# Input-projection panels 4 to 15 moved to split float32r products with GpSimd low parts, conformer convolution sums moved into PSUM, recurrence gates on three banks

A Trainium2 kernel in raw Bass, reviewed for correctness before it was run.

## The reference

~~~python
import jax, jax.numpy as jnp
from jax import lax
import numpy as np
D_MODEL = 1024
BATCH = 1
SEQ = 256
DEPTH = 1
D_RNN = D_MODEL
N_RNN_BLOCKS = 8
RNN_BLOCK = D_RNN // N_RNN_BLOCKS
RNN_CONV_W = 4
LRU_C = 8.0
D_CONF = D_MODEL
CONF_CONV_W = 31
N_GROUPS = 4
EXPERTS_PER_GROUP = 8
N_EXPERTS = N_GROUPS * EXPERTS_PER_GROUP
TOP_K_IN_GROUP = 2
D_EXPERT = 256
RMS_EPS = 1e-6
LN_EPS = 1e-5
SPLITS = (D_RNN, 2 * D_RNN, 2 * D_RNN + D_CONF, 2 * D_RNN + 2 * D_CONF,
          2 * D_RNN + 2 * D_CONF + D_MODEL)
D_IN_PROJ = 2 * D_RNN + 2 * D_CONF + 2 * D_MODEL
kernel_name = "hawk_conformer_hmoe_block"
def rms_norm(x, g):
    xf = x.astype(jnp.float32)
    y = xf * lax.rsqrt(jnp.mean(xf * xf, axis=-1, keepdims=True) + RMS_EPS)
    return (y * g.astype(jnp.float32)).astype(x.dtype)
def layer_norm(x, g, b):
    xf = x.astype(jnp.float32)
    mu = jnp.mean(xf, axis=-1, keepdims=True)
    var = jnp.mean(jnp.square(xf - mu), axis=-1, keepdims=True)
    y = (xf - mu) * lax.rsqrt(var + LN_EPS)
    return (y * g.astype(jnp.float32) + b.astype(jnp.float32)).astype(x.dtype)
def causal_depthwise_conv(x, w, b):
    k, c = w.shape
    out = lax.conv_general_dilated(
        x, w[:, None, :].astype(x.dtype), window_strides=(1,), padding=[(k - 1, 0)],
        dimension_numbers=("NWC", "WIO", "NWC"), feature_group_count=c)
    return out + b.astype(x.dtype)
def block_diag_linear(x, w, b):
    bsz, s, _ = x.shape
    xh = x.reshape(bsz, s, N_RNN_BLOCKS, RNN_BLOCK)
    y = jnp.einsum("bshi,hij->bshj", xh, w.astype(x.dtype)) + b.astype(x.dtype)
    return y.reshape(bsz, s, N_RNN_BLOCKS * RNN_BLOCK)
def rg_lru(x, w_r, b_r, w_i, b_i, a_param):
    r = jax.nn.sigmoid(block_diag_linear(x, w_r, b_r).astype(jnp.float32))
    i = jax.nn.sigmoid(block_diag_linear(x, w_i, b_i).astype(jnp.float32))
    log_a = LRU_C * r * jax.nn.log_sigmoid(a_param.astype(jnp.float32))
    a = jnp.exp(log_a)
    bx = jnp.sqrt(-jnp.expm1(2.0 * log_a)) * (i * x.astype(jnp.float32))
    def combine(left, right):
        a_l, b_l = left
        a_r, b_r = right
        return a_l * a_r, a_r * b_l + b_r
    _, h = lax.associative_scan(combine, (a, bx), axis=1)
    return h.astype(x.dtype)
def token_mixer(u, w_in, rnn_conv_w, rnn_conv_b, lru_w_r, lru_b_r, lru_w_i, lru_b_i,
                lru_a_param, w_rnn_out, conf_conv_w, conf_conv_b, conf_ln_g, conf_ln_b,
                w_conf_out, w_out):
    z = u @ w_in.astype(u.dtype)
    u_rnn, u_gelu, c_val, c_gate, z_ga, z_gb = jnp.split(z, list(SPLITS), axis=-1)
    h = rg_lru(causal_depthwise_conv(u_rnn, rnn_conv_w, rnn_conv_b),
               lru_w_r, lru_b_r, lru_w_i, lru_b_i, lru_a_param)
    y_a = (h * jax.nn.gelu(u_gelu)) @ w_rnn_out.astype(u.dtype)
    c = c_val * jax.nn.sigmoid(c_gate)
    c = causal_depthwise_conv(c, conf_conv_w, conf_conv_b)
    c = jax.nn.silu(layer_norm(c, conf_ln_g, conf_ln_b))
    y_b = c @ w_conf_out.astype(u.dtype)
    mixed = jax.nn.sigmoid(z_ga) * y_a + jax.nn.sigmoid(z_gb) * y_b
    return mixed @ w_out.astype(u.dtype)
def hierarchical_moe(u, w_group_router, b_group_router, w_expert_router, b_expert_router,
                     w_gate, w_up, w_down):
    bsz, s, d = u.shape
    t = u.reshape(bsz * s, d)
    n_tok = t.shape[0]
    g_logits = (t @ w_group_router.astype(t.dtype)).astype(jnp.float32) + b_group_router.astype(jnp.float32)
    g_probs = jax.nn.softmax(g_logits, axis=-1)
    g_val, g_idx = lax.top_k(g_probs, 1)
    e_logits = (t @ w_expert_router.astype(t.dtype)).astype(jnp.float32) + b_expert_router.astype(jnp.float32)
    e_logits = e_logits.reshape(n_tok, N_GROUPS, EXPERTS_PER_GROUP)
    g_onehot = jax.nn.one_hot(g_idx[:, 0], N_GROUPS, dtype=jnp.float32)
    sel_logits = jnp.einsum("tge,tg->te", e_logits, g_onehot)
    in_probs = jax.nn.softmax(sel_logits, axis=-1)
    e_val, e_idx = lax.top_k(in_probs, TOP_K_IN_GROUP)
    e_val = e_val / jnp.sum(e_val, axis=-1, keepdims=True)
    weights = g_val * e_val
    expert_id = g_idx * EXPERTS_PER_GROUP + e_idx
    combine = jnp.einsum("tk,tke->te", weights,
                         jax.nn.one_hot(expert_id, N_EXPERTS, dtype=jnp.float32)).astype(t.dtype)
    out = jnp.zeros_like(t)
    for e in range(N_EXPERTS):
        hid = jax.nn.silu(t @ w_gate[e].astype(t.dtype)) * (t @ w_up[e].astype(t.dtype))
        out = out + combine[:, e:e + 1] * (hid @ w_down[e].astype(t.dtype))
    return out.reshape(bsz, s, d)
def setup_inputs(seed: int = 0) -> dict:
    key = jax.random.key(seed)
    ks = jax.random.split(key, 24)
    f32 = jnp.float32
    L = DEPTH
    def nrm(k, shape, scale):
        return jax.random.normal(k, shape, f32) * scale
    a0 = jax.random.uniform(ks[6], (L, D_RNN), f32, 0.9, 0.999)
    return {
        "x": jax.random.normal(ks[0], (BATCH, SEQ, D_MODEL), f32),
        "g_mix": 1.0 + nrm(ks[1], (L, D_MODEL), 0.01),
        "w_in": nrm(ks[2], (L, D_MODEL, D_IN_PROJ), D_MODEL ** -0.5),
        "rnn_conv_w": nrm(ks[3], (L, RNN_CONV_W, D_RNN), RNN_CONV_W ** -0.5),
        "rnn_conv_b": nrm(ks[4], (L, D_RNN), 0.01),
        "lru_w_r": nrm(ks[5], (L, N_RNN_BLOCKS, RNN_BLOCK, RNN_BLOCK), RNN_BLOCK ** -0.5),
        "lru_b_r": nrm(ks[7], (L, N_RNN_BLOCKS, RNN_BLOCK), 0.01),
        "lru_w_i": nrm(ks[8], (L, N_RNN_BLOCKS, RNN_BLOCK, RNN_BLOCK), RNN_BLOCK ** -0.5),
        "lru_b_i": nrm(ks[9], (L, N_RNN_BLOCKS, RNN_BLOCK), 0.01),
        "lru_a_param": jnp.log(a0) - jnp.log1p(-a0),
        "w_rnn_out": nrm(ks[10], (L, D_RNN, D_MODEL), D_RNN ** -0.5),
        "conf_conv_w": nrm(ks[11], (L, CONF_CONV_W, D_CONF), CONF_CONV_W ** -0.5),
        "conf_conv_b": nrm(ks[12], (L, D_CONF), 0.01),
        "conf_ln_g": 1.0 + nrm(ks[13], (L, D_CONF), 0.01),
        "conf_ln_b": nrm(ks[14], (L, D_CONF), 0.01),
        "w_conf_out": nrm(ks[15], (L, D_CONF, D_MODEL), D_CONF ** -0.5),
        "w_out": nrm(ks[16], (L, D_MODEL, D_MODEL), D_MODEL ** -0.5),
        "g_ffn": 1.0 + nrm(ks[17], (L, D_MODEL), 0.01),
        "w_group_router": nrm(ks[18], (L, D_MODEL, N_GROUPS), D_MODEL ** -0.5),
        "b_group_router": nrm(ks[19], (L, N_GROUPS), 0.01),
        "w_expert_router": nrm(ks[20], (L, D_MODEL, N_EXPERTS), D_MODEL ** -0.5),
        "b_expert_router": nrm(ks[21], (L, N_EXPERTS), 0.01),
        "w_gate": nrm(ks[22], (L, N_EXPERTS, D_MODEL, D_EXPERT), D_MODEL ** -0.5),
        "w_up": nrm(ks[23], (L, N_EXPERTS, D_MODEL, D_EXPERT), D_MODEL ** -0.5),
        "w_down": nrm(jax.random.fold_in(key, 99), (L, N_EXPERTS, D_EXPERT, D_MODEL), D_EXPERT ** -0.5),
        "g_final": 1.0 + nrm(jax.random.fold_in(key, 100), (D_MODEL,), 0.01),
    }
def reference(x, g_mix, w_in, rnn_conv_w, rnn_conv_b, lru_w_r, lru_b_r, lru_w_i, lru_b_i,
              lru_a_param, w_rnn_out, conf_conv_w, conf_conv_b, conf_ln_g, conf_ln_b,
              w_conf_out, w_out, g_ffn, w_group_router, b_group_router, w_expert_router,
              b_expert_router, w_gate, w_up, w_down, g_final):
    h = x
    for l in range(DEPTH):
        h = h + token_mixer(rms_norm(h, g_mix[l]), w_in[l], rnn_conv_w[l], rnn_conv_b[l],
                            lru_w_r[l], lru_b_r[l], lru_w_i[l], lru_b_i[l], lru_a_param[l],
                            w_rnn_out[l], conf_conv_w[l], conf_conv_b[l], conf_ln_g[l],
                            conf_ln_b[l], w_conf_out[l], w_out[l])
        h = h + hierarchical_moe(rms_norm(h, g_ffn[l]), w_group_router[l], b_group_router[l],
                                 w_expert_router[l], b_expert_router[l], w_gate[l], w_up[l],
                                 w_down[l])
    return rms_norm(h, g_final)
_drawn_inputs = setup_inputs
def setup_inputs(seed=0):
    import zlib
    import numpy as np
    out = dict(_drawn_inputs(seed))
    spreads = {}
    factors = {'g_mix': 12.03,
     'rnn_conv_b': 8.801,
     'lru_b_r': 36.98,
     'lru_b_i': 29.551,
     'conf_ln_g': 200.0,
     'conf_ln_b': 200.0,
     'b_group_router': 21.568,
     'b_expert_router': 64.0,
     'g_final': 181.31,
     'conf_conv_b': 8.0,
     'g_ffn': 8.0}
    for name, (base, spread) in spreads.items():
        noise = np.random.default_rng([zlib.crc32(name.encode()), seed]).standard_normal(out[name].shape)
        drawn = base * np.exp(spread * noise) if base else spread * noise
        out[name] = __import__('jax').numpy.asarray(drawn.astype(out[name].dtype))
    for name, factor in factors.items():
        out[name] = (out[name] * factor).astype(out[name].dtype)
    return out
~~~

## The kernel before

This version passed the check below.

Parts that the change does not touch are left out, as marked.

~~~python
from contextlib import ExitStack
import concourse.bass as bass
from concourse import mybir
F32 = mybir.dt.float32
F32R = mybir.dt.float32r
BF16 = mybir.dt.bfloat16
I32 = mybir.dt.int32
ALU = mybir.AluOpType
ACT = mybir.ActivationFunctionType
ENG = mybir.EngineType
AX = mybir.AxisListType.X
P = 128
T = 256
TC = T // P
D = 1024
KC = D // P
CONVW = 31
RNNW = 4
LRU_C = 8.0
RMS_EPS = 1e-6
LN_EPS = 1e-5
NG = 4
NE = 32
PER_GROUP = NE // NG
FE = 256
FC = FE // P
SLOTS = 64
QUAD = 4
NQ = NE // QUAD
PANEL = 2048
PN = PANEL // KC
SEG = D // PN
NMIX = 9 * SEG
UNITS = 6
RING = 8
SPAN = 4
SPAN_UNITS = SPAN * UNITS
EXTRA = 20
LOW = 6
K_RNN, K_GELU, K_GA, K_GB, K_YA, K_YB, K_WOUT = (n * SEG for n in range(2, 9))
SPLIT = [1, 2, 3] + list(range(K_GA, NMIX))
HI_SLOT, MIX_SLOT = SEG, 2 * SEG
R_GMIX, R_RCB, R_RCW, R_BR, R_BI, R_A, R_CCB, R_LNG, R_LNB, R_GFFN, R_CCW = 0, 1, 2, 6, 7, 8, 9, 10, 11, 12, 13
NROW = R_CCW + CONVW
def bcast(ap, axis, n):
    shape = list(ap.shape)
    shape[axis] = n
    return ap.broadcast_to(shape)
def build(nc, x, g_mix, w_in, rnn_conv_w, rnn_conv_b, lru_w_r, lru_b_r, lru_w_i, lru_b_i, lru_a_param,
          w_rnn_out, conf_conv_w, conf_conv_b, conf_ln_g, conf_ln_b, w_conf_out, w_out, g_ffn,
          w_group_router, b_group_router, w_expert_router, b_expert_router, w_gate, w_up, w_down,
          g_final, out):
    stack = ExitStack()
    mixer_mem = ExitStack()
    def sb(name, shape, dt=F32, where=None):
        return (where or stack).enter_context(nc.sbuf_tensor(name, shape, dt))
    def loop(engine, lo, hi):
        return nc.Fori(lo, hi, engines=(engine,), hint_back_edge=True)
    def sem(name):
        return stack.enter_context(nc.semaphore(name))
    with stack:
        with ExitStack() as alias:
            ring = sb("ring", [P, 2 * LOW, PANEL], F32, alias)
        ring_r = sb("ring_r", [P, 2 * LOW, PANEL], F32R)
# ... lines 65 to 82 left out
        wslot = sb("wslot", [P, 2])
        ssp = sb("ssp", [P, TC, SEG])
        u_hi = sb("u_hi", [P, KC, T], F32R, mixer_mem)
        u_lo = sb("u_lo", [P, KC, T], F32R, mixer_mem)
        MIXER = [("bufG", 0), ("cpad", CONVW - 1), ("bufC", 0), ("bufA", RNNW - 1), ("gateA", 0),
                 ("bufB", 0), ("bufD", 0), ("gateB", 0)]
        with ExitStack() as alias:
            bufG, cpad, bufC, bufA, gateA, bufB, bufD, gateB = (
                sb(name, [P, KC, T + pad], F32, alias) for name, pad in MIXER)
        bufG_r, cpad_r, bufC_r, bufA_r, gateA_r, _, _, _ = (
            sb(name + "_r", [P, KC, T + pad], F32R, mixer_mem) for name, pad in MIXER)
        vecs = bufB[0:NROW, 0:4, :].rearrange("p a b -> p (a b)")
        rdiag = bufD[:, 0, :].rearrange("p (t a) -> p t a", t=TC)
        lruw = gateB[:, :, :].rearrange("p (w a) (h j) -> p w (a h) j", w=2, h=2)
        lsc = sb("lsc", [P, 8, KC], F32, mixer_mem)
        cacc = sb("cacc", [P, 2, T], F32, mixer_mem)
        lnw = sb("lnw", [P, 3, T], F32, mixer_mem)
        mixer_mem.close()
        moe_mem = stack
        ring_high = sb("ring_high", [P, 2 * (RING - LOW), PANEL], F32, moe_mem)
        with ExitStack() as alias:
            hg = sb("hg", [P, TC, D], F32, alias)
        xslot = sb("xslot", [P, KC, QUAD * SLOTS], F32, moe_mem)
        hn_hi = sb("hn_hi", [P, TC, D], F32R, moe_mem)
        hn_lo = sb("hn_lo", [P, TC, D], F32R, moe_mem)
        sel = sb("sel", [P, TC, QUAD * SLOTS], F32R, moe_mem)
        gffn = sb("gffn", [P, D], F32, moe_mem)
        gfin = sb("gfin", [P, D], F32, moe_mem)
        y_hi = sb("y_hi", [P, D], F32R, moe_mem)
        y_lo = sb("y_lo", [P, D], F32R, moe_mem)
        sgate = sb("sgate", [P, FE], F32, moe_mem)
# ... lines 114 to 122 left out
        ps = stack.enter_context(nc.psum_tensor("ps", [P, 8, 512], F32))
# ... lines 124 to 132 left out
        out_done = sem("out_done")
        gp_step = sem("gp_step")
        dve_step = sem("dve_step")
        act_step = sem("act_step")
        dve_rdiag = sem("dve_rdiag")
        pe_rstd = sem("pe_rstd")
        dve_rstd = sem("dve_rstd")
        dve_u = sem("dve_u")
        pe_par = sem("pe_par")
        par_ready = sem("par_ready")
        act_ssq = sem("act_ssq")
        dve_var = sem("dve_var")
        act_std = sem("act_std")
        act_whi = sem("act_whi")
        dve_wlo = sem("dve_wlo")
        act_split = sem("act_split")
        dve_split = sem("dve_split")
        act_lexp = sem("act_lexp")
        act_tap = sem("act_tap")
        act_ctap = sem("act_ctap")
        dve_labs = sem("dve_labs")
        dve_lsc = sem("dve_lsc")
        pe_chunk = sem("pe_chunk")
        act_evac = sem("act_evac")
        dve_conv4 = sem("dve_conv4")
        pe_lru = sem("pe_lru")
        act_lru = sem("act_lru")
        dve_lru = sem("dve_lru")
        dve_cmul = sem("dve_cmul")
        dve_conv = sem("dve_conv")
        pe_sum = sem("pe_sum")
# ... lines 164 to 216 left out
        SEG_RNN, SEG_GELU, SEG_CVAL, SEG_CGATE, SEG_GA, SEG_GB = range(6)
        C_HALVES = (slice(0, KC // 2), slice(KC // 2, KC))
# ... lines 219 to 229 left out
        def _(sp):
# ... lines 231 to 248 left out
            def place_free(first, n):
# ... lines 250 to 253 left out
                if part < 2:
                    sp.wait_ge((pe_gu_half, pe_gu)[part], g * 2 + (pair + 1))
                else:
                    sp.wait_ge(pe_down, g * 2 + (pair + 2))
            order = [(seg, p) for p in range(SEG) for seg in (SEG_CVAL, SEG_CGATE)]
            order += [(seg, p) for seg in (SEG_RNN, SEG_GELU, SEG_GA, SEG_GB, 6, 7, 8) for p in range(SEG)]
            for k in range(NMIX):
                if k >= SEG:
                    sp.wait_ge(pe_chunk, KC + 2 * (k - SEG + 1))
                seg, p = order[k]
                if seg < 6:
                    src = win_v[:, :, seg * D + p * PN: seg * D + (p + 1) * PN]
                else:
                    src = tail_v[seg - 6][:, :, p * PN:(p + 1) * PN]
                sp.dma_start(slot_kn(ring, MIX_SLOT + k % SEG), src).then_inc(mixw_full[k % SEG], 16)
                if k in (K_RNN, K_RNN + SEG // 2):
                    load_unit(0, (k - K_RNN) // 2)
                if k == K_YB + 1:
                    load_unit(LOW // UNITS, LOW)
            sp.wait_ge(pe_chunk, KC + 8 * KC)
            sp.wait_ge(dve_yb, 1)
            sp.dma_start(gffn[:, :], bcast(g_ffn, 0, P)).then_inc(gains_in, 16)
# ... lines 276 to 296 left out
            for tc in range(TC):
                for half in range(2):
                    cols = slice(half * D // 2, (half + 1) * D // 2)
                    sp.wait_ge(dve_out, 2 * tc + half + 1)
                    sp.dma_start(out_v[:, tc, cols], hres[:, tc, cols]).then_inc(out_done, 16)
            sp.wait_ge(out_done, 16 * 2 * TC)
        @block.gpsimd
        def _(gp):
            n = [0]
            def link(ins):
                n[0] += 1
                ins.then_inc(gp_step, 1)
                gp.wait_ge(gp_step, n[0])
            link(gp.memset(ident[:, :], 0.0))
            link(gp.memset(ones[:, :], 1.0))
# ... lines 312 to 322 left out
            for half in (slice(0, SLOTS), slice(SLOTS, P)):
                link(gp.iota(slot_no[half, :], pattern=[[0, 1]], base=1, channel_multiplier=1,
                             allow_small_or_imprecise_dtypes=True))
            link(gp.tensor_scalar(selT[:, :, :].rearrange("p a (b t) -> p (a b) t", b=TC),
                                  bcast(ones[:, :].rearrange("p (a t) -> p a t", a=1), 1, 2 * TC),
                                  0.0, None, ALU.mult))
            gp.memset(wslot[:, :], 0.0).then_inc(dve_ws, 1)
            gp.wait_ge(dve_ws, 1)
            link(gp.memset(pair_row[:, :, :], 0.0))
            link(gp.affine_select(out=pair_row[:, :, :].rearrange("q a (b s) -> q (a b) s", b=2),
                                  in_=pair_row[:, :, :].rearrange("q a (b s) -> q (a b) s", b=2),
                                  compare_op=ALU.not_equal, fill=1.0, base=0,
                                  pattern=[[-1, QUAD], [0, SLOTS]], channel_multiplier=1))
            gp.wait_ge(mixw_full[SEG - 1], 16)
            gp.dma_start(lruw[:, 0, :, :], lru_w_r[0].rearrange("h i j -> i h j")).then_inc(lruw_in, 16)
            gp.dma_start(lruw[:, 1, :, :], lru_w_i[0].rearrange("h i j -> i h j")).then_inc(lruw_in, 16)
            gp.dma_start(wrt[:, :, 0:NG], rows_by_chunk(w_group_router[0])).then_inc(router_in, 16)
            gp.dma_start(wrt[:, :, NG:], rows_by_chunk(w_expert_router[0])).then_inc(router_in, 16)
            gp.dma_start(brt[:, 0:NG], bcast(b_group_router, 0, P)).then_inc(router_in, 16)
            gp.dma_start(brt[:, NG:], bcast(b_expert_router, 0, P)).then_inc(router_in, 16)
        @block.scalar
        def _(act):
            for r, v in param_rows[5:]:
                act.dma_start(vecs[r:r + v.shape[0], :], v).then_inc(vec_in, 16)
            def ready(func, n):
                act.activation(stat[:, 16 + n:17 + n], ones[:, 0:1], func)
            act.wait_ge(gp_step, 2)
            ready(ACT.Sqrt, 0)
            for tc in range(TC):
                act.wait_ge(x_in[tc], 16)
                act.activation(gateA[:, 4 * tc:4 * tc + 4, :].rearrange("p a b -> p (a b)"), hres[:, tc, :], ACT.Square,
                               accum_out=stat[:, tc:tc + 1]).then_inc(act_ssq, 1)
            act.wait_ge(dve_var, 1)
            act.activation(stat[:, 4:6], stat[:, 2:4], ACT.Sqrt).then_inc(act_std, 1)
            act.wait_ge(pe_chunk, KC)
            act.wait_ge(par_ready, 1)
            for c in range(KC):
                act.activation(actT[:, c, :], ps[:, c % 4, c // 4 * T:(c // 4 + 1) * T], ACT.Copy,
                               scale=par[:, c, R_GMIX:R_GMIX + 1]).then_inc(act_evac, 1)
            def take_conformer(i):
                for b in range(4):
                    act.wait_ge(pe_chunk, i * 4 + (KC + b + 1))
                    c = bass.ds(i * 2 + b % 2, 1)
                    d = cpad[:, c, CONVW - 1:] if b < 2 else gateA[:, c, :]
                    act.activation(d.rearrange("p a b -> p (a b)"), ps[:, b, 0:T],
                                   ACT.Copy if b < 2 else ACT.Sigmoid).then_inc(act_evac, 1)
            def weight_hi(k):
                act.wait_ge(mixw_full[k % SEG], 16 * (k // SEG + 1))
                act.activation(ring_r[:, HI_SLOT + k % SEG, :], ring[:, MIX_SLOT + k % SEG, :], ACT.Copy
                               ).then_inc(act_whi, 1)
            def take_panel(k, func, dst, before=None):
                for m in (2 * k, 2 * k + 1):
                    c = m % KC
                    act.wait_ge(pe_chunk, KC + m + 1)
                    if before:
                        before(c)
                    act.activation(dst[:, c, 0:T], ps[:, m % 4, 0:T], func).then_inc(act_evac, 1)
            def take_ga(p):
                take_panel(K_GA + p, ACT.Sigmoid, gateA, before=lambda c: act.wait_ge(dve_cmul, c + 1))
            def take_gb(p):
                take_panel(K_GB + p, ACT.Sigmoid, gateB)
            def take_ya(p):
                take_panel(K_YA + p, ACT.Copy, bufD)
            act.wait_ge(dve_u, KC)
            act.activation(u_hi[:, :, :], actT[:, :, :], ACT.Copy).then_inc(act_split, 1)
            for k in SPLIT[:3]:
                weight_hi(k)
            act.wait_ge(dve_labs, 1)
            act.activation(lsc[:, 1, :], lsc[:, 0, :], ACT.Exp, scale=-1.0).then_inc(act_lexp, 1)
            ready(ACT.Sigmoid, 3)
            def first_taps(i):
                act.wait_ge(dve_cmul, i * 2 + 2)
                for c in (2 * i, 2 * i + 1):
                    act.activation(bufC[:, c, :], cpad[:, c, 0:T], ACT.Identity, scale=par[:, c, R_CCW:R_CCW + 1],
                                   bias=par[:, c, R_CCB:R_CCB + 1]).then_inc(act_ctap, 1)
            def take_rnn(i):
                for b in range(4):
                    c = i * 4 + b
                    act.wait_ge(pe_chunk, 3 * KC + c + 1)
                    act.activation(bufA[:, c, RNNW - 1:], ps[:, b, 0:T], ACT.Copy).then_inc(act_evac, 1)
                    act.wait_ge(act_evac, 3 * KC + c + 1)
                    act.activation(bufB[:, c, :], bufA[:, c, 0:T], ACT.Identity, scale=par[:, c, R_RCW:R_RCW + 1],
                                   bias=par[:, c, R_RCB:R_RCB + 1]).then_inc(act_tap, 1)
            act.wait_ge(gp_step, 7)
            take_conformer(0)
            first_taps(0)
            with loop(ENG.Activation, 1, SEG - 1) as i:
                take_conformer(i)
            first_taps(1)
            take_conformer(SEG - 1)
            first_taps(2)
            take_rnn(0)
            take_rnn(1)
            for p in range(SEG):
                if p >= 2:
                    weight_hi(K_GA + p - 2)
                take_panel(K_GELU + p, ACT.Gelu_apprx_tanh, bufG)
            weight_hi(K_GA + 2)
            take_ga(0)
            for m in range(2 * KC):
                c, w = m // 2, m % 2
                act.wait_ge(pe_lru, m + 1)
                row = (R_BR, R_BI)[w]
                act.activation((bufC, bufD)[w][:, c, :], ps[:, 4 + m % 4, 0:T], ACT.Sigmoid,
                               bias=par[:, c, row:row + 1]).then_inc(act_lru, 1)
            weight_hi(K_GA + 3)
            act.wait_ge(dve_lsc, 1)
            act.wait_ge(act_lru, 2 * KC)
            act.wait_ge(dve_conv4, KC)
            for c in range(KC):
                act.activation(bufA[:, c, 0:T], bufC[:, c, :], ACT.Tanh, scale=lsc[:, 7, c:c + 1]
                               ).then_inc(act_lru, 1)
            weight_hi(K_GA + 4)
            take_ga(1)
            for c in range(KC):
                act.wait_ge(act_lru, 2 * KC + c + 1)
                act.activation(bufC[:, c, :], bufC[:, c, :], ACT.Exp, scale=lsc[:, 7, c:c + 1]
                               ).then_inc(act_lru, 1)
            weight_hi(K_GA + 5)
            take_ga(2)
            weight_hi(K_GA + 6)
            take_ga(3)
            act.wait_ge(dve_lru, 1)
            act.wait_ge(act_lru, 4 * KC)
            act.activation(bufB[:, :, :], bufC[:, :, :], ACT.Square).then_inc(act_lru, 1)
            act.wait_ge(dve_lru, 2)
            act.activation(bufA[:, :, 0:T], bufB[:, :, :], ACT.Sqrt, scale=-1.0).then_inc(act_lru, 1)
            weight_hi(K_GA + 7)
            take_gb(0)
# ... lines 452 to 454 left out
            act.wait_ge(dve_lru, 4)
            act.activation(bufA_r[:, :, 0:T], bufG[:, :, :], ACT.Copy).then_inc(act_split, 1)
            take_gb(2)
            act.wait_ge(dve_cent, 1)
            act.activation(bufB[:, :, :], cpad[:, :, CONVW - 1:], ACT.Square).then_inc(act_sq, 1)
            weight_hi(K_GA + 10)
            act.wait_ge(dve_cent, 2)
# ... lines 462 to 469 left out
            for half in C_HALVES:
                act.activation(cpad_r[:, half, 0:T], bufC[:, half, :], ACT.Copy).then_inc(act_split, 1)
            weight_hi(K_GA + 11)
            take_ya(1)
# ... lines 474 to 477 left out
            for p in range(SEG):
                weight_hi(K_YB + 2 + p)
                for c in (2 * p, 2 * p + 1):
                    act.wait_ge(dve_yb, 2 * c + 2)
                    act.activation(bufA_r[:, c, 0:T], gateA[:, c, :], ACT.Copy).then_inc(act_split, 1)
            weight_hi(K_WOUT + 2)
            weight_hi(K_WOUT + 3)
# ... lines 485 to 489 left out
            def take_hT(p):
                for c in (2 * p, 2 * p + 1):
                    act.wait_ge(pe_hT, c + 1)
                    act.activation(actT[:, c, :], ps[:, c % 2, 0:T], ACT.Copy).then_inc(act_hT, 1)
            ready(ACT.Sqrt, 1)
            for p in range(SEG):
# ... lines 496 to 519 left out
            with loop(ENG.Activation, 0, n_rounds * NQ) as g:
                for c in range(KC // 2):
# ... lines 522 to 524 left out
                    act.activation(xslot[:, 2 * c:2 * c + 2, :].rearrange("p a b -> p (a b)"), ps[:, 4 + c % 2, :],
                                   ACT.Copy).then_inc(act_xslot, 1)
                weighted_hi(1, g * 2 + 1, g * 4 + 1)
                for pair in range(2):
# ... lines 529 to 549 left out
        def _(v):
# ... lines 551 to 557 left out
            def weight_lo(k):
                v.wait_ge(act_whi, SPLIT.index(k) + 1)
                v.tensor_tensor(ring_r[:, MIX_SLOT + k % SEG, :], ring[:, MIX_SLOT + k % SEG, :],
                                ring_r[:, HI_SLOT + k % SEG, :].bitcast(F32), ALU.subtract).then_inc(dve_wlo, 1)
            def operand_lo(count, lo, full, hi):
                v.wait_ge(act_split, count)
                v.tensor_tensor(lo, full, hi.bitcast(F32), ALU.subtract).then_inc(dve_split, 1)
            v.wait_ge(act_ssq, TC)
            v.tensor_scalar(stat[:, 2:4], stat[:, 0:2], 1.0 / D, RMS_EPS, ALU.mult, ALU.add
# ... lines 567 to 578 left out
            for c in range(KC):
                v.wait_ge(act_evac, c + 1)
                v.tensor_tensor(actT[:, c, :], actT[:, c, :], lnw[:, 2, :], ALU.mult).then_inc(dve_u, 1)
            v.wait_ge(par_ready, 1)
# ... lines 583 to 601 left out
            v.scalar_tensor_tensor(out=lsc[:, 7, :], in0=lsc[:, 6, :], scalar=-2.0 * LRU_C,
                                   in1=lsc[:, 3, :], op0=ALU.mult, op1=ALU.add).then_inc(dve_lsc, 1)
            def conv(lo, hi, src, acc, dst, taps, w_row, b_row, before, done, between={}, first=0, start=None):
                per = 2 * (taps - 1 - first)
                base = n[0] - lo * per
                with loop(ENG.DVE, lo, hi) as i:
                    before(i)
                    for k in range(first, taps):
                        if k in between:
                            between[k](i)
                        for j in range(2):
# ... lines 613 to 616 left out
                            if k == 0:
                                b = par[:, c, b_row:b_row + 1].rearrange("p a b -> p (a b)")
                                ins = v.tensor_scalar(a, s, w, b, ALU.mult, ALU.add)
                            else:
                                if k > first:
                                    v.wait_ge(dve_step, i * per + (base + 2 * (k - 1 - first) + j + 1))
                                ins = v.scalar_tensor_tensor(out=d if k == taps - 1 else a, in0=s, scalar=w,
                                                             in1=start(c) if start and k == first else a, op0=ALU.mult, op1=ALU.add)
                            ins.then_inc(done if k == taps - 1 else dve_step, 1)
                n[0] += per * (hi - lo)
            def gated(i):
                v.wait_ge(act_evac, i * 4 + (KC + 4))
                for j in range(2):
                    cc = bass.ds(i * 2 + j, 1)
                    c = cpad[:, cc, CONVW - 1:].rearrange("p a b -> p (a b)")
                    v.tensor_tensor(c, c, gateA[:, cc, :].rearrange("p a b -> p (a b)"), ALU.mult
                                    ).then_inc(dve_cmul, 1)
            def conformer_conv(lo, hi, before, **how):
                conv(lo, hi, cpad, lambda c, j: cacc[:, j:j + 1, :], lambda c, j: cpad[:, c, CONVW - 1:],
                     CONVW, R_CCW, R_CCB, before, dve_conv, **how)
            v.wait_ge(gp_step, 14)
            gated(0)
            how = dict(first=1, start=lambda c: bufC[:, c, :].rearrange("p a b -> p (a b)"),
                       between={20: lambda i: gated(i + 1)})
            conformer_conv(0, 1, lambda i: v.wait_ge(act_ctap, 2), **how)
            def tap_and_sums(i):
                v.wait_ge(act_ctap, i * 2 + 2)
                v.wait_ge(dve_conv, i * 2)
            conformer_conv(1, 3, tap_and_sums, **how)
            conv(0, KC // 2, bufA, lambda c, j: bufB[:, c, :], lambda c, j: bufB[:, c, :], RNNW, R_RCW, R_RCB,
                 lambda i: v.wait_ge(act_tap, i * 2 + 2), dve_conv4, first=1)
            weight_lo(K_GA + 0)
            weight_lo(K_GA + 1)
            def input_and_sums(i):
                v.wait_ge(dve_cmul, KC)
                v.wait_ge(dve_conv, KC - 2)
            conformer_conv(3, 4, input_and_sums, between={5: lambda i: weight_lo(K_GA + 2), 18: lambda i: weight_lo(K_GA + 3),
                                          24: lambda i: weight_lo(K_GA + 4)})
            v.wait_ge(act_lru, 2 * KC)
            v.wait_ge(dve_conv4, KC)
            v.tensor_tensor(bufD[:, :, :], bufD[:, :, :], bufB[:, :, :], ALU.mult).then_inc(dve_lru, 1)
            weight_lo(K_GA + 5)
            v.wait_ge(act_lru, 4 * KC + 1)
            v.scalar_tensor_tensor(out=bufB[:, :, :], in0=bufB[:, :, :], scalar=1.0, in1=bufA[:, :, 0:T],
                                   op0=ALU.add, op1=ALU.mult).then_inc(dve_lru, 1)
            weight_lo(K_GA + 6)
            v.wait_ge(act_lru, 4 * KC + 2)
            v.tensor_tensor(bufD[:, :, :], bufD[:, :, :], bufA[:, :, 0:T], ALU.mult).then_inc(dve_lru, 1)
            v.wait_ge(dve_lru, 3)
            for c in range(KC):
# ... lines 667 to 669 left out
            v.wait_ge(dve_step, last)
            v.wait_ge(act_evac, 5 * KC)
            v.tensor_tensor(bufG[:, :, :], bufG[:, :, :], bufB[:, :, :], ALU.mult).then_inc(dve_lru, 1)
            centred = cpad[:, :, CONVW - 1:]
            v.wait_ge(pe_sum, 1)
            link(v.tensor_scalar(lnw[:, 0, :], ps[:, 4, 0:T], 1.0 / D, None, ALU.mult))
            v.tensor_tensor(centred, centred, bcast(lnw[:, 0:1, :], 1, KC), ALU.subtract).then_inc(dve_cent, 1)
            operand_lo(2, bufG_r[:, :, :], bufG[:, :, :], bufA_r[:, :, 0:T])
            weight_lo(K_GA + 8)
# ... lines 679 to 689 left out
            weight_lo(K_GA + 13)
            v.wait_ge(act_evac, 8 * KC)
            link(v.tensor_tensor(gateA[:, :, :], gateA[:, :, :], bufD[:, :, :], ALU.mult))
            for p in range(SEG):
                for c in (2 * p, 2 * p + 1):
                    v.wait_ge(pe_chunk, KC + 7 * KC + c + 1)
                    v.tensor_tensor(gateB[:, c, :], gateB[:, c, :], ps[:, c % 4, 0:T], ALU.mult).then_inc(dve_yb, 1)
                    v.wait_ge(dve_yb, 2 * c + 1)
                    v.tensor_tensor(gateA[:, c, :], gateA[:, c, :], gateB[:, c, :], ALU.add).then_inc(dve_yb, 1)
                for c in (2 * p, 2 * p + 1):
                    operand_lo(5 + c, gateA_r[:, c, :], gateA[:, c, :], bufA_r[:, c, 0:T])
                weight_lo(K_YB + 2 + p)
            weight_lo(K_WOUT + 2)
            for p in range(SEG):
# ... lines 704 to 715 left out
                for tc in range(TC):
                    v.wait_ge(dve_h, 2 * p + tc + 1)
                    cols = slice(p * PN, (p + 1) * PN)
                    v.tensor_tensor(hg[:, tc, cols], hres[:, tc, cols], gffn[:, cols], ALU.mult).then_inc(dve_hg, 1)
            v.wait_ge(act_ssq, TC + 2 * SEG)
            link(v.tensor_reduce(stat[:, 0:2], ssp[:, :, :], AX, ALU.add))
# ... lines 722 to 747 left out
            link(v.tensor_reduce(stat[:, 12:14], gl, AX, ALU.max))
            v.tensor_tensor(rt[:, 0, :, 0:NG], gl, bcast(col(12), 2, NG), ALU.subtract).then_inc(dve_route, 1)
            first_of(rt[:, 2, :, 0:NG], gl, col(12), NG, 3)
            link(v.tensor_scalar(rt[:, 3, :, 0:NG], rt[:, 2, :, 0:NG], -1.0, 1e30, ALU.add, ALU.mult))
# ... lines 752 to 762 left out
            link(v.tensor_reduce(stat[:, 10:12], rt[:, 7, :, :], AX, ALU.max))
            v.tensor_tensor(stat[:, 8:10], stat[:, 10:12], stat[:, 12:14], ALU.subtract).then_inc(dve_route, 1)
            first_of(rt[:, 8, :, :], rt[:, 7, :, :], col(10), NE, 6)
            v.tensor_tensor(mask[:, :, :], rt[:, 5, :, :], rt[:, 8, :, :], ALU.add).then_inc(dve_mask, 1)
# ... lines 767 to 781 left out
            v.wait_ge(dve_rank, 1)
            fill_sel(slice(0, QUAD)).then_inc(dve_sel, 1)
            link(v.tensor_reduce(stat[:, 12:13], ps[:, 6, 2 * NE:3 * NE], AX, ALU.max))
            link(v.tensor_scalar(stat[:, 13:14], stat[:, 12:13], float(SLOTS), 1.0, ALU.is_gt, ALU.add))
# ... lines 786 to 807 left out
            link(v.tensor_copy(hi, rt[:, 10, :, :]))
            v.tensor_tensor(lo, rt[:, 10, :, :], hi.bitcast(F32), ALU.subtract).then_inc(dve_comb, 1)
            v.wait_ge(rounds_ready, 1)
            n_rounds = nc.values_load(rounds[0:1, 0:1], engines=[ENG.DVE], min_val=1, max_val=4)
            own = n[0]
            v.wait_ge(dve_ws, 1)
            def weighted_lo(pair, yhis):
                v.wait_ge(act_yhi, yhis)
                v.scalar_tensor_tensor(out=y_lo[:, :], in0=ps[:, 6:8, :].rearrange("p a b -> p (a b)"),
                                       scalar=wslot[:, pair:pair + 1], in1=y_hi[:, :].bitcast(F32),
                                       op0=ALU.mult, op1=ALU.subtract).then_inc(dve_ylo, 1)
            with loop(ENG.DVE, 0, n_rounds) as r:
                with loop(ENG.DVE, 0, NQ) as q:
                    g = r * NQ + q
                    weighted_lo(1, g * 2 + 1)
                    for pair in range(2):
# ... lines 824 to 836 left out
                        else:
                            fill_sel(bass.ds((q + 1) * QUAD, QUAD)).then_inc(dve_sel, 1)
                v.wait_ge(dve_sel, (r + 1) * NQ + 1)
                v.tensor_scalar(rank[:, :, :], rank[:, :, :], -float(SLOTS), None, ALU.add).then_inc(dve_step, 1)
# ... lines 841 to 863 left out
        def _(pe):
# ... lines 865 to 869 left out
            for tc in range(TC):
                pe.wait_ge(x_in[tc], 16)
                for c in range(KC):
                    last = pe.transpose(ps[:, c % 4, c // 4 * T + tc * P:c // 4 * T + (tc + 1) * P],
                                        hres[:, tc, c * P:(c + 1) * P], ident[:, :])
            last.then_inc(pe_chunk, KC)
            pe.wait_ge(vec_in, 16 * 11)
            for c in range(KC):
# ... lines 878 to 885 left out
            keep_warm(7)
            def whole_panel(s, p, first=False):
                pe.wait_ge(mixw_full[p], s * 16 + 16)
                w = slot_kn(ring, MIX_SLOT + p)
                for m in (2 * p, 2 * p + 1):
                    pe.wait_ge(act_evac, s * KC + max(KC + m - 3, KC))
                    for k in range(KC):
                        if first:
                            pe.wait_ge(dve_u, k + 1)
                        last = pe.matmul(ps[:, m % 4, 0:T], w[:, k, (m % 2) * P:(m % 2 + 1) * P],
                                         actT[:, k, :], start=(k == 0), stop=(k == KC - 1))
                    last.then_inc(pe_chunk, 1)
            def split_products(dst, w_hi, w_lo, x_hi, x_lo, before=None):
                for k in range(KC):
                    if before:
                        before(k)
                    pe.matmul(dst, w_hi(k), x_hi(k), start=(k == 0), stop=False)
                    pe.matmul(dst, w_hi(k), x_lo(k), start=False, stop=False)
                    last = pe.matmul(dst, w_lo(k), x_hi(k), start=False, stop=(k == KC - 1))
                return last
            def split_panel(k, x_hi, x_lo, before):
                pe.wait_ge(dve_wlo, SPLIT.index(k) + 1)
                w_hi, w_lo = slot_kn(ring_r, HI_SLOT + k % SEG), slot_kn(ring_r, MIX_SLOT + k % SEG)
                for m in (2 * k, 2 * k + 1):
                    before(m)
                    cols = slice((m % 2) * P, (m % 2 + 1) * P)
                    split_products(ps[:, m % 4, 0:T], lambda c: w_hi[:, c, cols], lambda c: w_lo[:, c, cols],
                                   lambda c: x_hi[:, c, 0:T], lambda c: x_lo[:, c, 0:T]).then_inc(pe_chunk, 1)
            def evac_bank(m):
                pe.wait_ge(act_evac, KC + max(m - 3, 0))
            whole_panel(0, 0, first=True)
            pe.wait_ge(dve_split, 1)
            for k in SPLIT[:3]:
                split_panel(k, u_hi, u_lo, evac_bank)
            with loop(ENG.PE, 1, K_GA // SEG) as s:
                for p in range(SEG):
                    whole_panel(s, p)
            def recurrence_gates():
                pe.wait_ge(lruw_in, 32)
                for m in range(2 * KC):
                    c, w = m // 2, m % 2
                    if w == 0:
                        pe.wait_ge(dve_conv4, c + 1)
                    if m >= 4:
                        pe.wait_ge(act_lru, m - 3)
                    pe.matmul(ps[:, 4 + m % 4, 0:T], lruw[:, w, c, :], bufB[:, c, :], start=True, stop=True
                              ).then_inc(pe_lru, 1)
            def channel_sums(src, bank):
                for c in range(KC):
                    last = pe.matmul(ps[:, bank, 0:T], ones[:, :], src[:, c, :], start=(c == 0), stop=(c == KC - 1))
                last.then_inc(pe_sum, 1)
            for k in range(K_GA, K_YA):
                split_panel(k, u_hi, u_lo, evac_bank)
                if k == K_GA:
                    recurrence_gates()
                if k == K_GB:
                    pe.wait_ge(dve_conv, KC)
                    channel_sums(cpad[:, :, CONVW - 1:], 4)
                if k == K_YA - 1:
                    pe.wait_ge(act_sq, 1)
                    channel_sums(bufB, 5)
            pe.wait_ge(dve_split, 2)
            for k in range(K_YA, K_YB):
                split_panel(k, bufA_r, bufG_r, evac_bank)
            pe.wait_ge(dve_split, 4)
            def yb_bank(m):
                m -= 2 * K_YB
                if m < 4:
                    pe.wait_ge(act_evac, 8 * KC + m - 3)
                else:
                    pe.wait_ge(dve_yb, 2 * (m - 3) - 1)
            for k in range(K_YB, K_WOUT):
                split_panel(k, cpad_r, bufC_r, yb_bank)
            def h_transposes(p):
                for c in (2 * p, 2 * p + 1):
                    if c >= 2:
                        pe.wait_ge(act_hT, c - 1)
                    for tc in range(TC):
                        pe.wait_ge(dve_h, 2 * p + tc + 1)
                        last = pe.transpose(ps[:, c % 2, tc * P:(tc + 1) * P], hres[:, tc, c * P:(c + 1) * P],
                                            ident[:, :])
                    last.then_inc(pe_hT, 1)
            def logits(p):
                for c in (2 * p, 2 * p + 1):
                    pe.wait_ge(act_hT, c + 1)
                    for tc in range(TC):
                        last = pe.matmul(ps[:, 2 + tc, 0:NG + NE], actT[:, c, tc * P:(tc + 1) * P], wrt[:, c, :],
                                         start=(c == 0), stop=(c == KC - 1))
                return last
            for p in range(SEG):
                pe.wait_ge(dve_wlo, SPLIT.index(K_WOUT + p) + 1)
                w_hi, w_lo = slot_kn(ring_r, HI_SLOT + p), slot_kn(ring_r, MIX_SLOT + p)
                for tc in range(TC):
                    if p:
                        pe.wait_ge(dve_h, 2 * (p - 1) + tc + 1)
                    tok = slice(tc * P, (tc + 1) * P)
                    split_products(ps[:, 4 + tc, 0:PN], lambda k: bufA_r[:, k, tok], lambda k: gateA_r[:, k, tok],
                                   lambda k: w_hi[:, k, :], lambda k: w_lo[:, k, :],
                                   before=(lambda k: pe.wait_ge(dve_split, 4 + k + 1)) if p == tc == 0 else None
                                   ).then_inc(pe_wout, 1)
                if p >= 1:
                    h_transposes(p - 1)
                if p == 2:
                    pe.wait_ge(dve_gw, KC)
                if p >= 2:
                    logits(p - 2)
# ... lines 992 to 1112 left out
_INS = ["x", "g_mix", "w_in", "rnn_conv_w", "rnn_conv_b", "lru_w_r", "lru_b_r", "lru_w_i", "lru_b_i",
# ... lines 1114 to 1116 left out
def kernel(**inputs):
# ... lines 1118 to 1122 left out
    for name in _INS:
        a = np.ascontiguousarray(inputs[name])
        arrays[f"in_{name}"] = a
        args.append(nc.dram_tensor(f"in_{name}", a.shape, mybir.dt.from_np(a.dtype), kind="ExternalInput").ap())
    shape = inputs["x"].shape
    out = nc.dram_tensor("out", shape, F32, kind="ExternalOutput").ap()
# ... lines 1129 to 1132 left out
~~~

## The change

Input-projection panels 4 to 15 stop using full fp32 matmuls and use the same three-product float32r split that panels 1 to 3 and 16 to 35 already use. ScalarE writes the high part of each panel three panels ahead, and the otherwise idle GpSimd engine subtracts it to make the low part, in two halves, so VectorE gets no extra work. The conformer convolution keeps its running sums in PSUM bank 7 instead of the SBUF buffer `cacc`. The recurrence gates give up that bank and rotate over banks 4 to 6.

~~~diff
--- before.py
+++ after.py
@@ -37,10 +37,14 @@
 SPAN_UNITS = SPAN * UNITS
 EXTRA = 20
 LOW = 6
 K_RNN, K_GELU, K_GA, K_GB, K_YA, K_YB, K_WOUT = (n * SEG for n in range(2, 9))
-SPLIT = [1, 2, 3] + list(range(K_GA, NMIX))
+SPLIT = list(range(1, NMIX))
+POOL_LO = range(SEG, K_GA)
+DVE_LO = [k for k in SPLIT if k not in POOL_LO]
 HI_SLOT, MIX_SLOT = SEG, 2 * SEG
+GATE_BANKS, ACC_BANK = 3, 7
+WLO_PARTS = 2
 R_GMIX, R_RCB, R_RCW, R_BR, R_BI, R_A, R_CCB, R_LNG, R_LNB, R_GFFN, R_CCW = 0, 1, 2, 6, 7, 8, 9, 10, 11, 12, 13
 NROW = R_CCW + CONVW
 def bcast(ap, axis, n):
     shape = list(ap.shape)
@@ -94,9 +98,8 @@
         vecs = bufB[0:NROW, 0:4, :].rearrange("p a b -> p (a b)")
         rdiag = bufD[:, 0, :].rearrange("p (t a) -> p t a", t=TC)
         lruw = gateB[:, :, :].rearrange("p (w a) (h j) -> p w (a h) j", w=2, h=2)
         lsc = sb("lsc", [P, 8, KC], F32, mixer_mem)
-        cacc = sb("cacc", [P, 2, T], F32, mixer_mem)
         lnw = sb("lnw", [P, 3, T], F32, mixer_mem)
         mixer_mem.close()
         moe_mem = stack
         ring_high = sb("ring_high", [P, 2 * (RING - LOW), PANEL], F32, moe_mem)
@@ -144,8 +147,9 @@
         dve_var = sem("dve_var")
         act_std = sem("act_std")
         act_whi = sem("act_whi")
         dve_wlo = sem("dve_wlo")
+        gp_wlo = sem("gp_wlo")
         act_split = sem("act_split")
         dve_split = sem("dve_split")
         act_lexp = sem("act_lexp")
         act_tap = sem("act_tap")
@@ -339,8 +343,15 @@
             gp.dma_start(wrt[:, :, 0:NG], rows_by_chunk(w_group_router[0])).then_inc(router_in, 16)
             gp.dma_start(wrt[:, :, NG:], rows_by_chunk(w_expert_router[0])).then_inc(router_in, 16)
             gp.dma_start(brt[:, 0:NG], bcast(b_group_router, 0, P)).then_inc(router_in, 16)
             gp.dma_start(brt[:, NG:], bcast(b_expert_router, 0, P)).then_inc(router_in, 16)
+            for k in POOL_LO:
+                gp.wait_ge(act_whi, SPLIT.index(k) + 1)
+                for part in range(WLO_PARTS):
+                    cols = slice(part * PANEL // WLO_PARTS, (part + 1) * PANEL // WLO_PARTS)
+                    gp.tensor_tensor(ring_r[:, MIX_SLOT + k % SEG, cols], ring[:, MIX_SLOT + k % SEG, cols],
+                                     ring_r[:, HI_SLOT + k % SEG, cols].bitcast(F32), ALU.subtract
+                                     ).then_inc(gp_wlo, 1)
         @block.scalar
         def _(act):
             for r, v in param_rows[5:]:
                 act.dma_start(vecs[r:r + v.shape[0], :], v).then_inc(vec_in, 16)
@@ -358,15 +369,15 @@
             act.wait_ge(par_ready, 1)
             for c in range(KC):
                 act.activation(actT[:, c, :], ps[:, c % 4, c // 4 * T:(c // 4 + 1) * T], ACT.Copy,
                                scale=par[:, c, R_GMIX:R_GMIX + 1]).then_inc(act_evac, 1)
-            def take_conformer(i):
-                for b in range(4):
-                    act.wait_ge(pe_chunk, i * 4 + (KC + b + 1))
-                    c = bass.ds(i * 2 + b % 2, 1)
-                    d = cpad[:, c, CONVW - 1:] if b < 2 else gateA[:, c, :]
-                    act.activation(d.rearrange("p a b -> p (a b)"), ps[:, b, 0:T],
-                                   ACT.Copy if b < 2 else ACT.Sigmoid).then_inc(act_evac, 1)
+            def take_conformer(k):
+                for j in range(2):
+                    c = k // 2 * 2 + j
+                    act.wait_ge(pe_chunk, KC + 2 * k + j + 1)
+                    d = cpad[:, c, CONVW - 1:] if k % 2 == 0 else gateA[:, c, :]
+                    act.activation(d, ps[:, (2 * k + j) % 4, 0:T], ACT.Copy if k % 2 == 0 else ACT.Sigmoid
+                                   ).then_inc(act_evac, 1)
             def weight_hi(k):
                 act.wait_ge(mixw_full[k % SEG], 16 * (k // SEG + 1))
                 act.activation(ring_r[:, HI_SLOT + k % SEG, :], ring[:, MIX_SLOT + k % SEG, :], ACT.Copy
                                ).then_inc(act_whi, 1)
@@ -395,36 +406,37 @@
                 for c in (2 * i, 2 * i + 1):
                     act.activation(bufC[:, c, :], cpad[:, c, 0:T], ACT.Identity, scale=par[:, c, R_CCW:R_CCW + 1],
                                    bias=par[:, c, R_CCB:R_CCB + 1]).then_inc(act_ctap, 1)
             def take_rnn(i):
-                for b in range(4):
-                    c = i * 4 + b
+                for c in (2 * i, 2 * i + 1):
+                    b = c % 4
                     act.wait_ge(pe_chunk, 3 * KC + c + 1)
                     act.activation(bufA[:, c, RNNW - 1:], ps[:, b, 0:T], ACT.Copy).then_inc(act_evac, 1)
                     act.wait_ge(act_evac, 3 * KC + c + 1)
                     act.activation(bufB[:, c, :], bufA[:, c, 0:T], ACT.Identity, scale=par[:, c, R_RCW:R_RCW + 1],
                                    bias=par[:, c, R_RCB:R_RCB + 1]).then_inc(act_tap, 1)
             act.wait_ge(gp_step, 7)
-            take_conformer(0)
-            first_taps(0)
-            with loop(ENG.Activation, 1, SEG - 1) as i:
-                take_conformer(i)
-            first_taps(1)
-            take_conformer(SEG - 1)
-            first_taps(2)
-            take_rnn(0)
-            take_rnn(1)
-            for p in range(SEG):
-                if p >= 2:
-                    weight_hi(K_GA + p - 2)
-                take_panel(K_GELU + p, ACT.Gelu_apprx_tanh, bufG)
-            weight_hi(K_GA + 2)
+            for k in range(K_GA):
+                if k < K_RNN:
+                    take_conformer(k)
+                elif k < K_GELU:
+                    take_rnn(k - K_RNN)
+                else:
+                    take_panel(k, ACT.Gelu_apprx_tanh, bufG)
+                if k == 1:
+                    first_taps(0)
+                if k == 5:
+                    first_taps(1)
+                if k == K_RNN + 2:
+                    first_taps(2)
+                if k >= 1:
+                    weight_hi(k + 3)
             take_ga(0)
             for m in range(2 * KC):
                 c, w = m // 2, m % 2
                 act.wait_ge(pe_lru, m + 1)
                 row = (R_BR, R_BI)[w]
-                act.activation((bufC, bufD)[w][:, c, :], ps[:, 4 + m % 4, 0:T], ACT.Sigmoid,
+                act.activation((bufC, bufD)[w][:, c, :], ps[:, 4 + m % GATE_BANKS, 0:T], ACT.Sigmoid,
                                bias=par[:, c, row:row + 1]).then_inc(act_lru, 1)
             weight_hi(K_GA + 3)
             act.wait_ge(dve_lsc, 1)
             act.wait_ge(act_lru, 2 * KC)
@@ -631,9 +643,11 @@
                     c = cpad[:, cc, CONVW - 1:].rearrange("p a b -> p (a b)")
                     v.tensor_tensor(c, c, gateA[:, cc, :].rearrange("p a b -> p (a b)"), ALU.mult
                                     ).then_inc(dve_cmul, 1)
             def conformer_conv(lo, hi, before, **how):
-                conv(lo, hi, cpad, lambda c, j: cacc[:, j:j + 1, :], lambda c, j: cpad[:, c, CONVW - 1:],
+                def conv_acc(j):
+                    return ps[:, ACC_BANK, j * T:(j + 1) * T].rearrange("p (a b) -> p a b", a=1)
+                conv(lo, hi, cpad, lambda c, j: conv_acc(j), lambda c, j: cpad[:, c, CONVW - 1:],
                      CONVW, R_CCW, R_CCB, before, dve_conv, **how)
             v.wait_ge(gp_step, 14)
             gated(0)
             how = dict(first=1, start=lambda c: bufC[:, c, :].rearrange("p a b -> p (a b)"),
@@ -903,9 +917,12 @@
                     pe.matmul(dst, w_hi(k), x_lo(k), start=False, stop=False)
                     last = pe.matmul(dst, w_lo(k), x_hi(k), start=False, stop=(k == KC - 1))
                 return last
             def split_panel(k, x_hi, x_lo, before):
-                pe.wait_ge(dve_wlo, SPLIT.index(k) + 1)
+                if k in POOL_LO:
+                    pe.wait_ge(gp_wlo, WLO_PARTS * (POOL_LO.index(k) + 1))
+                else:
+                    pe.wait_ge(dve_wlo, DVE_LO.index(k) + 1)
                 w_hi, w_lo = slot_kn(ring_r, HI_SLOT + k % SEG), slot_kn(ring_r, MIX_SLOT + k % SEG)
                 for m in (2 * k, 2 * k + 1):
                     before(m)
                     cols = slice((m % 2) * P, (m % 2 + 1) * P)
@@ -914,22 +931,19 @@
             def evac_bank(m):
                 pe.wait_ge(act_evac, KC + max(m - 3, 0))
             whole_panel(0, 0, first=True)
             pe.wait_ge(dve_split, 1)
-            for k in SPLIT[:3]:
+            for k in range(1, K_GA):
                 split_panel(k, u_hi, u_lo, evac_bank)
-            with loop(ENG.PE, 1, K_GA // SEG) as s:
-                for p in range(SEG):
-                    whole_panel(s, p)
             def recurrence_gates():
                 pe.wait_ge(lruw_in, 32)
                 for m in range(2 * KC):
                     c, w = m // 2, m % 2
                     if w == 0:
                         pe.wait_ge(dve_conv4, c + 1)
-                    if m >= 4:
-                        pe.wait_ge(act_lru, m - 3)
-                    pe.matmul(ps[:, 4 + m % 4, 0:T], lruw[:, w, c, :], bufB[:, c, :], start=True, stop=True
+                    if m >= GATE_BANKS:
+                        pe.wait_ge(act_lru, m - GATE_BANKS + 1)
+                    pe.matmul(ps[:, 4 + m % GATE_BANKS, 0:T], lruw[:, w, c, :], bufB[:, c, :], start=True, stop=True
                               ).then_inc(pe_lru, 1)
             def channel_sums(src, bank):
                 for c in range(KC):
                     last = pe.matmul(ps[:, bank, 0:T], ones[:, :], src[:, c, :], start=(c == 0), stop=(c == KC - 1))
@@ -972,9 +986,9 @@
                         last = pe.matmul(ps[:, 2 + tc, 0:NG + NE], actT[:, c, tc * P:(tc + 1) * P], wrt[:, c, :],
                                          start=(c == 0), stop=(c == KC - 1))
                 return last
             for p in range(SEG):
-                pe.wait_ge(dve_wlo, SPLIT.index(K_WOUT + p) + 1)
+                pe.wait_ge(dve_wlo, DVE_LO.index(K_WOUT + p) + 1)
                 w_hi, w_lo = slot_kn(ring_r, HI_SLOT + p), slot_kn(ring_r, MIX_SLOT + p)
                 for tc in range(TC):
                     if p:
                         pe.wait_ge(dve_h, 2 * (p - 1) + tc + 1)
~~~

## The check

The check is the build for the chip, then a run in the instruction-level simulator with its race detector on. The run must end, and the outputs must be finite and agree with the reference within bounds. The ways it can end:

A. it passes
B. a data race: two accesses to the same memory (SBUF, PSUM or DRAM) that nothing orders, a PSUM bank conflict among them
C. a semaphore race: a wait that different increments can meet, or an increment or clear that is not ordered with a wait and can change what the wait sees
D. deadlock or hang: instructions wait on each other for ever, whether the build finds the cycle, the simulator stops, or the run times out
E. NaN or inf turns up in an output or on the way
F. wrong values: finite, but they differ from the reference by more than the check allows
G. a read of memory that was never written or still holds another tile's data, or an access out of bounds
H. the build refuses the kernel: no space, an operand or instruction that the hardware rules do not allow, or a check of the builder such as low-precision accumulation
I. the chip stops the program with an error

## The review, before the run

Here `SEG` = 4, `KC` = 8, `K_RNN` = 8, `K_GELU` = 12, `K_GA` = 16. `SPLIT` is 1..35, `POOL_LO` is 4..15, and `DVE_LO` is 1, 2, 3, 16..35, which equals the old `SPLIT`.

**Counts for the split weights.** ScalarE issues `weight_hi` for 1, 2, 3, then `weight_hi(k + 3)` for k = 1..15 gives 4..18. The next visible call is `weight_hi(K_GA + 3)` = 19. The order equals `SPLIT`, so `SPLIT.index(k) + 1` is the right `act_whi` value for VectorE and GpSimd. GpSimd adds 2 per panel and PE waits `WLO_PARTS * (POOL_LO.index(k) + 1)`: 2 for panel 4, 24 for panel 15. VectorE still makes low parts in `DVE_LO` order; panel 16 waits for 4, as before.

**Ring slots.** The DMA of panel k waits `pe_chunk >= KC + 2 * (k - SEG + 1)`, so panel k-4 is finished. PE had waited on `gp_wlo`, GpSimd on `act_whi`, and ScalarE on `mixw_full`. The chain closes for the MIX slot. `weight_hi(k)` waits for that DMA, so the HI slot is also past its last PE and GpSimd read. The in-place subtraction is elementwise, and its two 1024-column halves are disjoint.

**Projection banks.** Chunk m uses bank m % 4. `evac_bank` waits `KC + m - 3`, so chunk m-4 has been read. `take_conformer(k)` reads `(2 * k + j) % 4` at `KC + 2 * k + j + 1`. `take_rnn(i)` uses `3 * KC + c + 1`, equal to KC + 16 + c + 1. `act_evac` still rises in chunk order, so `gated` keeps its meaning.

**Deadlock.** `first_taps(1)` blocks ScalarE at k = 5 until `gated(1)` runs at tap 20 of convolution 0. That needs `act_ctap` 2 and `act_evac` KC + 8, both reached by k = 3. `first_taps(2)` at k = 10 needs `gated(2)`, which needs `act_ctap` 4 and `act_evac` KC + 12, reached at k = 5. `weight_hi(k + 3)` needs only PE panel k-1. VectorE's fourth convolution waits for highs 18 to 20. ScalarE reaches these after conv4 has released the gates, and conv4 comes earlier on VectorE. No cycle found.

**Bank 7.** The two sums fill 2 × 256 fp32, exactly one bank. Each tap has at most one PSUM input, `in1`; the data and the pointer scalar are in SBUF. The Trainium skill's PSUM page limits VectorE to one PSUM tensor input and 4-byte writes, and both hold. `dve_step` orders taps. `v.wait_ge(dve_conv, i * 2)` and the `KC - 2` wait order reuse between trips. The first tap writes before any read. No other access to bank 7 is visible while the convolutions run. Any earlier PE use precedes `pe_chunk`, then `act_evac`, then `gated`.

**Gate banks.** Gate m waits `act_lru >= m - 2`, so gate m-3 has been read; ScalarE uses the same modulus. Gate 15 now lands in bank 4, which `channel_sums(..., 4)` reuses. Panel 20 first waits `act_evac` KC + 38, from `take_ga(2)`, after ScalarE's own `act_lru` wait of 2 * KC. Safe.

**Memory.** Removing `cacc` moves `lnw` down 2 KiB. The visible early MoE load, `load_unit(LOW // UNITS, LOW)`, goes to the start of the mixer region, over the spent `u_hi` and `u_lo`. `lnw` is finished before the YB panels.

**Shapes and numerics.** `conv_acc` returns [P, 1, T], as the old slice did. The split drops only low times low, as panels 1 to 3 and 16 to 35 already do.

**Least trust.** The GpSimd `tensor_tensor` with a float32r output is an instruction form with no precedent in the visible code. Unseen uses of `SPLIT`, `cacc` or bank 7 come next.

A 85%, B 4%, C 1%, D 3%, E 1%, F 2%, G 1%, H 3%, I 0%.
Forecast: A.

## The result

The version passed the check. It also gave the right result on a Trainium2 chip.

## Which parts matter

Each of these was run through the same check:

- the change without its part at lines 362 to 400 (from `def take_conformer(i):`) of the kernel before: was refused by the build ("IndexError: For AP AP { tensor: Py(0x7f43fad28680), offset: Int(0), ap: BoxedI64Pairs([[2288, 128], [286, 8], [1, 286]]), const_val: None, runtime_checks: RuntimeChecks(None), dep_tracking_offset: None }, index DynSlice(start=8, size=1, step=1), with start_max=8, for dimension 1 is out of range [0, 8). This range may be overly conservative - you can refine it with nc.s_assert_within/ge/le() /   line 1143, in kernel: build(nc, *args, out) /   line 354, in build: @block.scalar")
- the change without its part at lines 918 to 976 (from `for k in SPLIT[:3]:`) of the kernel before: failed with a data race ("RaceCondition: Single-core race (core 0) / READ(ring) without proper synchronization with prior op WRITE(ring_r) which is Pool instruction #27, but this READ is only synchronized with Pool instructions through #20. / Prior Instruction I-663 :  PL TensorTensor wait:S[act_whi]>=4 out=[dt.float32r@ring_r_set+16384:[[24576, 128], [1, 1024]]] in=[dt.float32@ring_set+16384:[[24576, 128], [1, 1024]], dt.float32@ring_r_set+8192:[[24576, 128], [1, 1024]]] op=AluOpType.subtract  update:S[gp_wlo]++1")

## Why

The version passed the check, and it gave the right result on a Trainium2 chip. The two runs with a part left out show two places where parts of the change depend on each other.

**The MIX slot.** `ring` and `ring_r` are the same bytes. GpSimd overwrites the fp32 panel with its low part, so PE must not read the slot earlier. `split_panel` orders this with `pe.wait_ge(gp_wlo, WLO_PARTS * (POOL_LO.index(k) + 1))`: 2 for panel 4, 24 for panel 15, against two increments per panel.

The run without lines 918 to 976 put back the fp32 loop over `whole_panel`, which waits only for `mixw_full` and `act_evac`. It failed with "READ(ring) without proper synchronization with prior op WRITE(ring_r)". The printed write is panel 4's first half: offset 16384 is slot 8, or `MIX_SLOT`, and `act_whi>=4` equals `SPLIT.index(4) + 1`. The message does not name the reader. The first unguarded read in that build is `whole_panel` at s = 1, p = 0.

**Slot reuse.** The DMA for panel k waits `pe_chunk >= KC + 2 * (k - SEG + 1)`, so PE has finished panel k-4. Because PE waited for GpSimd, and GpSimd waited for `act_whi`, all readers of both slots are done. `weight_hi(k)` comes after that DMA.

**ScalarE's panels.** `take_conformer` now takes one panel k, with `c = k // 2 * 2 + j` and bank `(2 * k + j) % 4`. The run without lines 362 to 400 kept the old four-chunk body under the new loop. Its `bass.ds(i * 2 + b % 2, 1)` reaches start 8 at k = 4, and the build refused it: "start=8 ... out of range [0, 8)".

**Two index lists.** ScalarE makes highs 1 to 18 in `SPLIT` order before `take_ga(0)`, so `act_whi` uses `SPLIT.index`. VectorE makes only 23 lows, so `dve_wlo` uses `DVE_LO.index`. Had the output panels kept `SPLIT.index(K_WOUT + p) + 1`, the first would wait for 32, which 23 increments never reach. That hang was not run on its own.

**Bank 7.** The convolution sums fill 2 × 256 fp32 values, one whole bank. `dve_step` orders the taps, and `v.wait_ge(dve_conv, i * 2)` and `KC - 2` order the trips. Gates use `4 + m % GATE_BANKS`, banks 4 to 6, on both PE and ScalarE. With modulus 4, gate 3 would land in bank 7 while the fourth convolution can still be summing there. This was not isolated by a run.

**Gate banks.** Gate m waits `act_lru >= m - 2`, so gate m-3 has been read. Gate 15 uses bank 4. The later `channel_sums` on bank 4 follows `act_evac` KC + 38, which ScalarE reaches in `take_ga(2)`, after its wait for all sixteen gates.

**First taps.** `first_taps(1)` at k = 5 needs `gated(1)`, which needs panels 2 and 3. `first_taps(2)` at k = 10 needs `gated(2)`, which needs panels 4 and 5. ScalarE has evacuated these by then, and has made the first taps (`act_ctap` 2 and 4) that VectorE's convolutions 0 and 1 wait for, so no cycle forms here.

**Not settled.** The second run undid the PE loop, the gate banks and the output wait together, and only its first failure is printed. No run isolates the removal of `cacc`, the split into two halves or the error margin. Some code that touches the same memory is left out above, so the pass alone covers it.

## On a chip

The result states a right answer on a Trainium2 chip, so GpSimd's float32r subtraction and VectorE's sums in bank 7 held there. The Trainium skill's page "PSUM — Partial Sum Buffer" says that two engines on one bank and quadrant at once raise an error and can corrupt data; how wide the margin of timing is beyond that run is not shown. Nothing shown tells what contention for the SBUF port pair shared by GpSimd and VectorE costs this kernel in time.

## The review in hindsight

The forecast was right. The deciding step was the closed chain for the shared slot: "PE had waited on `gp_wlo`, GpSimd on `act_whi`, and ScalarE on `mixw_full`". The run that put back the PE loop without the `gp_wlo` wait failed with a race on exactly these bytes, so that link carries the weight the review gave it.

The second good step was to keep `SPLIT` and `DVE_LO` apart with numbers: `SPLIT.index(k) + 1` for `act_whi`, and `DVE_LO` equal to the old `SPLIT` for `dve_wlo`.

The review gave least trust to GpSimd's `tensor_tensor` with a float32r output, a form with no precedent in the visible code. The build, the simulator and the chip all accepted it. One detail was loose without bearing on the forecast: it placed highs 18 to 20 after conv4 had released the gates, but ScalarE makes high 18 at k = 15, before `take_ga(0)` and the gates.

It could have added why the gates had to leave bank 7: with modulus 4, gate 3 could write there during the fourth convolution. It checked the new modulus on both engines and found no other visible access to the bank while the convolutions run, which covers the printed code of the version under review.

## What to carry to other kernels

When an in-place step is put on another engine, find every reader of those bytes under every alias: check that each reader of the new contents waits on the new producer's semaphore, and that the producer waits for each reader of the old contents on another engine. A wait for the load alone became a race here. When a loop's index changes from a group to a single panel, rewrite every body that uses it: the old body ran past its tensor at the first extra trip. When one ordered list of work is split between two producers, each wait must count in the list of the engine that increments its semaphore.
